# A change to a kernel

A Trainium2 kernel in Tile. Each change is traced through the code before it is run; then its result is given, and at the end why.

## The inputs

From the reference program:

~~~python
D_MODEL = 1024
BATCH = 1
SEQ = 512
DEPTH = 2
DEC_BATCH = 8
DEC_SEQ = 1
PAST_LEN = 4096
PAGE_SIZE = 128
N_EVEN = (DEPTH + 1) // 2
N_ODD = DEPTH // 2
CONV_W = 4
CHUNK = 64
EPS = 1e-6
GDN_HEADS = 8
GDN_DK = 128
GDN_DV = 128
GDN_KW = GDN_HEADS * GDN_DK
GDN_VW = GDN_HEADS * GDN_DV
GDN_CONV_DIM = 2 * GDN_KW + GDN_VW
GLA_HEADS = 4
GLA_DK = D_MODEL // 2 // GLA_HEADS
GLA_DV = D_MODEL // GLA_HEADS
GLA_KW = GLA_HEADS * GLA_DK
GLA_VW = GLA_HEADS * GLA_DV
GLA_RANK = 16
GLA_TAU = 16.0
SSD_DI = 2 * D_MODEL
SSD_P = 64
SSD_HEADS = SSD_DI // SSD_P
SSD_N = 128
SSD_G = 4
SSD_CONV_DIM = SSD_DI + 2 * SSD_G * SSD_N
EVEN_SPLITS = (GDN_KW, GDN_KW, GDN_VW, GDN_VW, GDN_HEADS, GDN_HEADS, GLA_KW, GLA_KW, GLA_VW, GLA_VW, GLA_RANK)
EVEN_IN = sum(EVEN_SPLITS)
EVEN_OUT = GDN_VW + GLA_VW
ODD_SPLITS = (SSD_DI, SSD_CONV_DIM, SSD_HEADS)
ODD_IN = sum(ODD_SPLITS)
kernel_name = 'hybrid_gdn_gla_ssd_decode_step'
_first_inputs = setup_inputs
~~~

The reference program's inputs, by name, type and shape:

~~~text
x_prompt: float32 [1, 512, 1024]
x_sample: float32 [8, 1, 1024]
state_gdn_conv: float32 [1, 8, 3, 3072]
state_gdn: float32 [1, 8, 8, 128, 128]
state_gla: float32 [1, 8, 4, 128, 256]
state_ssd_conv: float32 [1, 8, 3, 3072]
state_ssd: float32 [1, 8, 32, 64, 128]
e_pre_g: float32 [1, 1024]
e_post_g: float32 [1, 1024]
e_w_in: float32 [1, 1024, 7200]
e_conv_w: float32 [1, 4, 3072]
e_conv_b: float32 [1, 3072]
gdn_a_log: float32 [1, 8]
gdn_dt_bias: float32 [1, 8]
gdn_norm_g: float32 [1, 128]
gla_w_lr: float32 [1, 16, 512]
gla_b_lr: float32 [1, 512]
gla_norm_g: float32 [1, 256]
e_w_out: float32 [1, 2048, 1024]
o_pre_g: float32 [1, 1024]
o_post_g: float32 [1, 1024]
o_w_in: float32 [1, 1024, 5152]
ssd_conv_w: float32 [1, 4, 3072]
ssd_conv_b: float32 [1, 3072]
ssd_dt_bias: float32 [1, 32]
ssd_a_log: float32 [1, 32]
ssd_d: float32 [1, 32]
ssd_norm_g: float32 [1, 2048]
o_w_out: float32 [1, 2048, 1024]
~~~

## The kernel

This version passes the check below. Parts that the changes do not touch are left out, as marked.

~~~python
from contextlib import ExitStack
import concourse.bass as bass
import concourse.tile as tile
from concourse import mybir
from concourse._compat import with_exitstack
from concourse.masks import make_identity
F32 = mybir.dt.float32
F32R = mybir.dt.float32r
BF16 = mybir.dt.bfloat16
U8 = mybir.dt.uint8
AF = mybir.ActivationFunctionType
ALU = mybir.AluOpType
MULT, ADD, SUB, MIN, MAX, POW = ALU.mult, ALU.add, ALU.subtract, ALU.min, ALU.max, ALU.pow
P = 128
D = 1024
NK = D // P
TP = 512
NS = 8
T = TP + NS
HALF = (slice(0, 256), slice(256, T))
GROUPS = ((0, 1), (2, 3, 4))
C = 128
NC = TP // C
EPS = 1e-6
GH = 8
LH = 4
SH = 32
SG = 4
E_K, E_V, E_GG, E_B, E_A = 1024, 2048, 3072, 4096, 4104
E_LQ, E_LK, E_LV, E_LG, E_LR = 4112, 4624, 5136, 6160, 7184
O_X, O_B, O_C, O_DT = 2048, 4096, 4608, 5120
DKS = float(128 ** -0.5)
POOL_SPLIT = ((0, 8), (5, 8), (3, 8), (0, 8))
NXR = 2
PSET = ()
HEADN = 2
HEADT = ("dec", 2)
BG = 10
WARM = 17
AT = (2, 4, 6, 6, 7)
WEN = "dp"
STAGE = ("st", 4)
FINE = 0
SLOW = (3, 4)
SQD = ((0, 0), (1, 0), (2, 0), (3, 0))
SHARE = ((0, 0),(1,0), (2, 0), (3, 0), (4, 0)), ((0, 0), (2, 0))
LAST = (5, {7: ("dec", 2), 6: ("st",), 5: ("mix",)}), (4, {7: ("dec", 2), 6: ("st",)})
ALIAS = {}
# ... lines 49 to 58 left out
    state_ssd: bass.AP,
    e_pre_g: bass.AP,
    e_post_g: bass.AP,
    e_w_in: bass.AP,
    e_conv_w: bass.AP,
    e_conv_b: bass.AP,
    gdn_a_log: bass.AP,
    gdn_dt_bias: bass.AP,
    gdn_norm_g: bass.AP,
    gla_w_lr: bass.AP,
    gla_b_lr: bass.AP,
    gla_norm_g: bass.AP,
    e_w_out: bass.AP,
    o_pre_g: bass.AP,
    o_post_g: bass.AP,
    o_w_in: bass.AP,
    ssd_conv_w: bass.AP,
    ssd_conv_b: bass.AP,
    ssd_dt_bias: bass.AP,
    ssd_a_log: bass.AP,
    ssd_d: bass.AP,
    ssd_norm_g: bass.AP,
    o_w_out: bass.AP,
    y_prompt: bass.AP,
    y_sample: bass.AP,
    gdn_conv_p: bass.AP,
    gdn_p: bass.AP,
    gla_p: bass.AP,
    ssd_conv_p: bass.AP,
    ssd_p: bass.AP,
    gdn_conv_s: bass.AP,
    gdn_s: bass.AP,
    gla_s: bass.AP,
    ssd_conv_s: bass.AP,
    ssd_s: bass.AP,
):
    nc = tc.nc
    act, dve, pool, pe = nc.scalar, nc.vector, nc.gpsimd, nc.tensor
    dma = nc.sync.dma_start
    cst = ctx.enter_context(tc.tile_pool(name="cst", bufs=1))
    wrk = ctx.enter_context(tc.tile_pool(name="wrk", bufs=1))
    drm = ctx.enter_context(tc.tile_pool(name="drm", bufs=1, space=bass.MemoryType.DRAM))
    psm = ctx.enter_context(tc.tile_pool(name="psm", bufs=1, space=bass.MemoryType.PSUM))
    BUFS = {
        "raw": 2, "w": 5, "ua": 16, "ub": 16, "kq": 8, "ap": 8, "vg": 8, "f1": 4, "pre": 3, "inv": 4, "ch": 5, "of": 4, "dec": 5, "hp": 1, "tail": 1, "kqg": 2, "sg": 2,
        "st": 2, "sb": 1, "smc": 6, "smp": 4, "sms": 9, "jk": 1, "c5": 4, "c2": 1, "jd": 1, "nss": 1, "nrs": 1, "ors": 3, "smt": 1, "s1": 3, "u1": 2, "s2": 2, "sp": 1, "row": 2,
    }
    PBUFS = {"pj": 2, "po": 2, "pr": 2, "px": 1, "ps": 1}
    uid = [0]
    def sb(shape, dt=F32, tag="f1"):
        uid[0] += 1
        return wrk.tile(shape, dt, name=f"{tag}_{uid[0]}", tag=tag, bufs=BUFS[tag])
    def const(shape, name, dt=F32):
        return cst.tile(shape, dt, name=name)
    def bank(tag):
        uid[0] += 1
        tag = ALIAS.get(tag, tag)
        return psm.tile([P, 512], F32, name=f"{tag}_{uid[0]}", tag=tag, bufs=PBUFS[tag])
    def scratch(shape, name):
        return drm.tile(shape, F32, name=name)
    def c4(ap):
        return ap.rearrange("p (c t) -> p c t", c=NC)
    def bc3(ap, n):
        return ap.unsqueeze(2).to_broadcast([ap.shape[0], ap.shape[1], n])
    def tt(eng, out, a, b, op):
        eng.tensor_tensor(out, a, b, op=op)
    def stt(out, a, s, b, op0, op1):
        dve.scalar_tensor_tensor(out, a, s, b, op0=op0, op1=op1)
    def chunk(c):
        return slice(c * C, (c + 1) * C)
    def chunk_sums(out, src):
        for c in range(NC):
            dve.tensor_tensor_scan(out[:, chunk(c)], ones[0:src.shape[0], :], src[:, chunk(c)], 0.0, op0=MULT, op1=ADD)
    def load_rows(main, extra, tags, between=None):
        rows = []
        for i in range(NC + 1):
            if i == 2 and between:
                between()
            src = main[i * P:(i + 1) * P, :] if i < NC else extra
            rows.append([])
            for q in range(2):
                xt = sb([P, TP], tag=tags[2 * i + q])[0:src.shape[0], :]
                dma(xt, src[:, q * TP:(q + 1) * TP])
                rows[i].append(xt)
        return rows
    def load_w(w, row0, col0):
        raw = sb([P, NK, P], tag="raw")
        dma(raw, w[row0:row0 + D, col0:col0 + P].rearrange("(k p) c -> p k c", p=P))
        return raw
    def xblock(rows, i, k):
        return rows[i][k // 4][:, (k % 4) * P:(k % 4 + 1) * P]
# ... lines 150 to 164 left out
    def early():
        dma(grow, e_pre_g[0].rearrange("(t f) -> t f", f=P))
        first.append(load_w(e_w_in[0], 0, E_K))
# ... lines 168 to 189 left out
    def load_wk(w, ks, col0):
        raw = sb([P, NK, P], tag="raw")
        for h in range(2):
            src = w[ks[4 * h] * P:(ks[4 * h] + 4) * P, col0:col0 + P]
            dma(raw[:, 4 * h:4 * h + 4], src.rearrange("(k p) c -> p k c", p=P))
        return raw
# ... lines 196 to 201 left out
    PJ = ["pj", "pj"]
    def split_w(raw, tag="w", parts=1, fine=None):
        out = []
        for r in range(parts):
# ... lines 206 to 208 left out
            wl = sb([P, n, P], F32R, tag="sb" if tag == "mix" else tag)
            if fine:
                for k, eng in ((slice(0, 4), fine[0]), (slice(4, 8), fine[1])):
                    act.activation(wh[:, k], rv[:, k], AF.Copy)
                    norms.append(eng.tensor_tensor(wl[:, k], rv[:, k], wh[:, k].bitcast(F32), op=SUB))
                return [(wh[:, k, :], wl[:, k, :]) for k in range(NK)]
            act.activation(wh, rv, AF.Copy)
            n_, m_ = POOL_SPLIT[3 if phase[0] == 0 and bg else phase[0]]
            m_ = m_ * n // NK if (nsplit[0] % 10 in PSET if PSET and phase[0] == 2 else n_ and nsplit[0] % n_ == n_ - 1) else 0
            for eng, k in ((dve, slice(0, n - m_)), (pool, slice(n - m_, n))):
                if k.start < k.stop:
                    tt(eng, wl[:, k], rv[:, k], wh[:, k].bitcast(F32), SUB)
            out += [(wh[:, k, :], wl[:, k, :]) for k in range(n)]
        nsplit[0] += 1
        return out
    def project_half(wts, rhs, b):
        ps = bank(PJ[npj[0] % len(PJ)])[:, 0:HALF[b].stop - HALF[b].start]
        npj[0] += 1
        for k in range(NK):
            uh, ul = rhs[k]
            wh, wl = wts[k]
            pe.matmul(ps, wh, uh[b], start=(k == 0), stop=False)
            pe.matmul(ps, wh, ul[b], start=False, stop=False)
            i0 = pe.matmul(ps, wl, uh[b], start=False, stop=(k == NK - 1))
        lastmm[:] = [i0.ins]
        return ps
    def project(wts, rhs):
        return [project_half(wts, rhs, b) for b in range(2)]
    def split_tile(tag):
        if tag == "u":
            return sb([P, 256], F32R, tag="ua"), sb([P, T - 256], F32R, tag="ub")
        t = sb([P, T], F32R, tag=tag)
        return t[:, HALF[0]], t[:, HALF[1]]
    def tick():
        for _ in range(BG):
            if bg and next(bg[0], None) is None:
                bg.pop(0)
    def drain():
        while bg:
            if next(bg[0], None) is None:
                bg.pop(0)
    def proj(w, col0, rhs, row0=0):
        tick()
        return project(split_w(load_w(w, row0, col0)), rhs)
    def hsl(ap, b):
        return ap[:, HALF[b]]
    def rsqrt_cols(out, ssum, scale, eps):
        pool.tensor_scalar(out, ssum, scale, eps, op0=MULT, op1=ADD)
        return pool.tensor_tensor(out, out, nhalf[0:out.shape[0], 0:out.shape[1]], op=POW)
    def norm_turn(rows, out, gain, tags, shared=False):
        ss = sb([P, NC + 1, 2], tag="nss")
        rs = sb([P, NC + 1], tag="nrs")
        u = [(split_tile("u"), split_tile(tags[k])) for k in range(NK)]
        def scales(c):
            n = P if c < NC else NS
            for q in range(2):
                if shared and q == 0:
                    junk = sb([P, TP], BF16, tag="dec")
                    dve.scalar_tensor_tensor(junk[0:n, :], rows[c][q], 1.0 / D, rows[c][q], op0=MULT, op1=MULT, accum_out=ss[0:n, c, q:q + 1])
                elif (c, q) in SQD:
                    dve.scalar_tensor_tensor(out[c][q], rows[c][q], 1.0 / D, rows[c][q], op0=MULT, op1=MULT, accum_out=ss[0:n, c, q:q + 1])
                else:
                    junk = sb([P, TP], BF16, tag="jk")
                    act.activation(junk[0:n, :], rows[c][q], AF.Square, scale=1.0 / 32.0, accum_out=ss[0:n, c, q:q + 1])
            if shared and c in SLOW:
                tt(pool, rs[0:n, c:c + 1], ss[0:n, c, 0:1], ss[0:n, c, 1:2], ADD)
                pool.tensor_scalar(rs[0:n, c:c + 1], rs[0:n, c:c + 1], 1.0, EPS, op0=MULT, op1=ADD)
            else:
                stt(rs[0:n, c:c + 1], ss[0:n, c, 0:1], EPS, ss[0:n, c, 1:2], ADD, ADD)
            norms.append(pool.tensor_tensor(rs[0:n, c:c + 1], rs[0:n, c:c + 1], nhalf[0:n, 0:1], op=POW))
        def half(b, between={}):
# ... lines 280 to 282 left out
            for q in range(2):
                for c in GROUPS[b]:
                    dve.tensor_scalar(out[c][q], rows[c][q], rs[0:rows[c][q].shape[0], c:c + 1], None, op0=MULT)
            for k in range(NK):
                ps = bank(("po", "pr")[k % 2 if shared else b])
                for i, c in enumerate(GROUPS[b]):
                    n = P if c < NC else NS
                    pe.transpose(ps[:, i * P:i * P + n], xblock(out, c, k), ident[0:n, 0:n])
                pv = ps[:, 0:HALF[b].stop - HALF[b].start]
                uh, ul = u[k]
                i1 = act.activation(uh[b], pv, AF.Copy, scale=gain(k))
                i2 = dve.scalar_tensor_tensor(ul[b], pv, gain(k), uh[b].bitcast(F32), op0=MULT, op1=SUB)
                for f in between.get(k, ()):
                    with tc.issue_after(i1.ins), tc.issue_after(i2.ins):
# ... lines 297 to 303 left out
    WE = {"pp": (pool, pool), "dp": (dve, pool), "dd": (dve, dve), "pd": (pool, dve)}[WEN]
# ... lines 305 to 308 left out
    xri = [0]
    sm = sb([P, T], tag="smt")
    for b in range(2):
        for i, dst in ((0, xrs[0][:, 3:3 + T]), (1, sm)):
# ... lines 313 to 322 left out
    vhalf = const([P, nv], "vhalf")
    act.activation(vhalf, vps[:, 2 * P:2 * P + nv], AF.Copy, scale=0.5)
    cvw = [const([P, 120], f"cvw{j}") for j in range(2)]
    for j in range(2):
        act.activation(cvw[j], vps[:, j * P:j * P + 120], AF.Copy, scale=0.5)
    start.close()
    def vec(nm, i=0, half=False):
        t = vhalf if half else vcol
        return t[:, voff[nm] + i:voff[nm] + i + 1]
# ... lines 332 to 353 left out
    def conv_history(state, cw, name):
        hp = sb([P, 24, NS], tag="hp")
        for g in range(3):
            rows = sb([24, D], tag="st")
            dma(rows, state[0, :, :, g * D:(g + 1) * D].rearrange("b i f -> (b i) f"))
            ps = bank("ps")
            for t in range(8):
                pe.transpose(ps[:, t * 24:(t + 1) * 24], rows[:, t * P:(t + 1) * P], ident[0:24, 0:24])
            pv = ps[:, 0:192].rearrange("p (t b i) -> p t b i", t=8, b=NS)
            dst = hp[:, g * 8:(g + 1) * 8, :]
            tmp = sb([P, 8, NS], tag="sms")
            for i in range(3):
                w = bc3(cw[:, i * 24 + g * 8:i * 24 + (g + 1) * 8], NS)
                if i == 0:
                    tt(dve, dst, pv[:, :, :, 0], w, MULT)
                else:
                    tt(dve, tmp, pv[:, :, :, i], w, MULT)
                    tt(dve, dst, dst, tmp, ADD)
        return hp
    def conv(halves, j, cw, hp, tail, dst):
# ... lines 374 to 376 left out
        for b in range(2) if halves else ():
            act.activation(hsl(xr[:, 3:3 + T], b), halves[b], AF.Copy)
        act.activation(a, xr[:, 3:3 + T], AF.Identity, scale=cw[:, 72 + j:73 + j], bias=cw[:, 96 + j:97 + j])
        pool.tensor_copy(tail[:, :, j], xr[:, TP:TP + 11])
        for i in range(3):
            stt(a[:, 0:TP], xr[:, i:i + TP], cw[:, i * 24 + j:i * 24 + j + 1], a[:, 0:TP], MULT, ADD)
        tt(dve, a[:, TP:T], a[:, TP:T], hp[:, j, :], ADD)
        th = sb([P, T], tag="f1")
        act.activation(th, a, AF.Tanh)
        stt(dst, th, 1.0, a, ADD, MULT)
    def conv_states(tail, hist, out_p, out_s):
        dma(out_s[0, :, 0:2, :], hist[0, :, 1:3, :])
        for c0, n in ((0, 3), (3, 4), (7, 4)):
            ps = bank("ps")
            pe.transpose(ps[0:n * 24, 0:P], tail[:, c0:c0 + n].rearrange("p c t -> p (c t)"), ident)
            rows = sb([n * 24, P], tag="row")
            act.activation(rows, ps[0:n * 24, 0:P], AF.Copy)
            if c0 == 0:
                dma(out_p[0, 0].rearrange("c (t f) -> (c t) f", f=P), rows)
            else:
                for c in range(n):
                    dma(out_s[0, c0 - 3 + c, 2, :].rearrange("(t f) -> t f", f=P), rows[c * 24:(c + 1) * 24, :])
    def gate(halves, g=None):
        g = g or sb([P, T], tag="vg")
        th = sb([P, T], tag="f1")
        for b in range(2) if halves else ():
            act.activation(hsl(g, b), halves[b], AF.Copy)
        act.activation(th, g, AF.Tanh, scale=0.5)
        stt(g, th, 1.0, g, ADD, MULT)
        return g
    def conv_gate(w, cols, rhs, j, cw, hp, tail, dst, last):
# ... lines 408 to 413 left out
        for b in range(2):
            for i in range(2):
                ph = project_half(wts[i], rhs, b)
                act.activation(hsl(into[i], b), ph, AF.Copy)
        conv(None, j, cw, hp, tail, dst)
        return gate(None, into[1])
    def log_sigmoid(z_, tag):
        e_ = sb([P, T], tag=tag)
        w_ = sb([P, T], tag=tag)
        stt(e_, z_, -1.0, z_, MULT, MIN)
        act.activation(e_, e_, AF.Exp)
        dve.tensor_scalar(w_, e_, 1.0, None, op0=ADD)
        stt(e_, w_, -1.0, e_, ADD, SUB)
        act.activation(w_, w_, AF.Ln)
        tt(pool, w_, w_, e_, SUB)
        stt(z_, z_, 0.0, w_, MIN, SUB)
    wlr = sb([P, TP], tag="c2")
    pool.memset(wlr, 0.0)
    dma(wlr[64:80, :], gla_w_lr[0])
# ... lines 433 to 436 left out
    with tc.issue_after(i1.ins):
        act.activation(ea, gsc[:, 1:2], AF.Exp)
    dve.tensor_scalar(zg, zg, ea, None, op0=MULT)
    smg = sb([P, T], tag="ch")
    act.activation(smg, sm, AF.Copy)
# ... lines 442 to 446 left out
    dma(sdr[1], zg[32:40, TP:T])
    sbc = sb([P, 2, GH, NS], tag="c5")
    dma(sbc, sdr.unsqueeze(0).to_broadcast([P, 2, GH, NS]))
    ps = bank("pr")
    for c in range(NC):
        pe.transpose(ps[:, chunk(c)], smg[:, chunk(c)], ident)
    gcol = const([P, NC, GH], "gcol")
    beta = const([P, NC, GH], "beta")
    act.activation(gcol, c4(ps)[:, :, 32:40], AF.Copy)
    act.activation(beta, c4(ps)[:, :, 0:8], AF.Exp, scale=-1.0)
    dve.tensor_scalar(beta, beta, 1.0, None, op0=ADD)
    dve.reciprocal(beta, beta)
    ps = bank("pr")
# ... lines 460 to 462 left out
    neg = const([P, NC, GH], "neg")
    pv = ps[:, 0:32].rearrange("p (c h) -> p c h", c=NC)
    act.activation(glast, pv, AF.Exp)
    tt(dve, kdc, pv, gcol, SUB)
    act.activation(kdc, kdc, AF.Exp)
    act.activation(neg, gcol, AF.Exp)
    dve.tensor_scalar(neg, neg, -1.0, None, op0=MULT)
    sbeta = const([P, GH, NS], "sbeta")
    seg = const([P, GH, NS], "seg")
    act.activation(sbeta, sbc[:, 0], AF.Exp, scale=-1.0)
    dve.tensor_scalar(sbeta, sbeta, 1.0, None, op0=ADD)
    dve.reciprocal(sbeta, sbeta)
    act.activation(seg, sbc[:, 1], AF.Exp)
    with tc.issue_after(lastmm[0]), tc.issue_after(i1.ins):
        hpe = conv_history(state_gdn_conv, cvw[0], "hpe")
# ... lines 478 to 480 left out
    osm = sb([P, 16, NS], tag="c5")
# ... lines 482 to 484 left out
    skq = sb([P, GH, NS, 2], tag="c5")
    svg = sb([P, 2, GH, NS], tag="c5")
# ... lines 487 to 490 left out
        rb = sb([P, TP], tag="pre")
# ... lines 492 to 495 left out
        act.activation(dm, dm, AF.Exp, scale=-1.0)
# ... lines 497 to 508 left out
        ssk = sb([P, NC], tag="smp")
        rec = sb([P, NC], tag="smp")
        junk = sb([P, C], BF16, tag="jd")
# ... lines 512 to 530 left out
    def gdn_qk(h):
        kq[h] = sb([P, T], tag="kq"), sb([P, T], tag="kq")
        for m, col in ((0, E_K), (1, 0)):
            conv(proj(e_w_in[0], col + h * P, u0) if h + m else None, (8 if m == 0 else 0) + h, cvw[0], hpe, taile, kq[h][m])
            pool.tensor_copy(skq[:, h, :, m], kq[h][m][:, TP:T])
        gdn_matrices(h)
    def gdn_blocks(h0):
        n = 64
        ub = sb([P, 32, 32], tag="st")[0:n]
        dma(ub, udr[h0:h0 + 4].rearrange("h c b j t -> (h c b) j t"))
        mb = sb([P, 32, 32], tag="st")[0:n]
# ... lines 542 to 544 left out
        tmpb = sb([P, 32, 32], tag="sb")[0:n]
# ... lines 546 to 606 left out
            sos.append(sb([P, NC], tag="smc"))
# ... lines 608 to 618 left out
                us.append(sb([P, C], tag="u1"))
# ... lines 620 to 623 left out
                sn = sb([P, C], tag="s1")
# ... lines 625 to 631 left out
                junk = sb([P, 256], BF16, tag="jk")[:, 0:C]
# ... lines 633 to 635 left out
            r = sb([P, NC], tag="smc")
# ... lines 637 to 649 left out
    def gdn_samples(h0):
# ... lines 651 to 653 left out
        sq = sb([P, 3, 4, NS], tag="sms")
# ... lines 655 to 659 left out
        rk = sb([P, 3, 4, NS], tag="sms")
# ... lines 661 to 665 left out
        kn = sb([P, 4, NS], tag="sms")
        tt(dve, kn, kv, rk[:, 0], MULT)
        er = sb([P, 4, NS], tag="sms")
        tt(dve, er, seg[:, hs], rk[:, 0], MULT)
        oo = sb([P, 4, NS], tag="sms")
        kqw = skq[:, hs].rearrange("p h b m -> p (h b m)")
        for h in range(h0, h0 + 4):
            j = h - h0
            w0 = min(16 * j, 32)
            st = sb([P, NS, C], tag="st")
# ... lines 676 to 680 left out
            rows = sb([P, 256], tag="row")
# ... lines 682 to 687 left out
            uu = sb([P, NS], tag="sms")
# ... lines 689 to 691 left out
            t2 = sb([P, NS], tag="sms")
            tt(dve, oo[:, j], pv[:, :, 1], eb, MULT)
            tt(dve, t2, rk[:, 2, j], uu, MULT)
            tt(dve, oo[:, j], oo[:, j], t2, ADD)
            ps = bank("ps")
            pe.transpose(ps[0:NS, 0:P], uu, ident)
            ur = sb([NS, 256], tag="row")
            act.activation(ur[:, 0:P], ps[0:NS, 0:P], AF.Copy)
            ud = scratch([NS, P], f"ud{h}")
            dma(ud, ur[:, 0:P])
            ubc = sb([P, NS, C], tag="sb")
            dma(ubc, ud.unsqueeze(0).to_broadcast([P, NS, C]))
            tt(pool, st, st, bc3(eb, C), MULT)
            tt(dve, ubc, ubc, bc3(kn[:, j], C), MULT)
            tt(dve, st, st, ubc, ADD)
            dma(gdn_s[0, :, h].rearrange("b d e -> d b e"), st)
        tt(pool, sq[:, 0], oo, oo, MULT)
        ps = bank("ps")
        pe.matmul(ps[:, 0:n], ones, sq[:, 0].rearrange("p h b -> p (h b)"), start=True, stop=True)
        rr = sb([P, n], tag="sms")
        stt(rr, ps[:, 0:n], 1.0 / 128.0, rk[:, 1].rearrange("p h b -> p (h b)"), MULT, ADD)
        tt(pool, rr, rr, nhalf[:, 0:n], POW)
        tt(pool, oo, oo, rr.rearrange("p (h b) -> p h b", h=4), MULT)
        stt(osm[:, hs], oo, vec("gdng", 0, True), svg[:, 1, hs], MULT, MULT)
    def gla_decay(h):
        la = sb([P, T], tag="dec")
        for b in range(2):
            ps = bank("px")
            pv = ps[:, 0:HALF[b].stop - HALF[b].start]
            pe.matmul(pv, wlr[:, h * P:(h + 1) * P], hsl(sm, b), start=True, stop=True)
            act.activation(hsl(la, b), pv, AF.Identity, bias=vec("glab", h))
        log_sigmoid(la, "dec")
        dve.tensor_scalar(la, la, 1.0 / 16.0, None, op0=MULT)
        b_ = sb([P, TP], tag="dec")
        chunk_sums(b_, la[:, 0:TP])
        mid = c4(b_)[:, :, 63:64]
        e1 = sb([P, T], tag="dec")
        e2 = sb([P, T], tag="dec")
        tt(dve, c4(e2[:, 0:TP]), c4(b_), mid.to_broadcast([P, NC, C]), SUB)
        act.activation(e1[:, 0:TP], e2[:, 0:TP], AF.Exp)
        act.activation(e2[:, 0:TP], e2[:, 0:TP], AF.Exp, scale=-1.0)
        pool.memset(e1[:, TP:T], 1.0)
        pool.memset(e2[:, TP:T], 1.0)
        em = sb([P, NC], tag="smc")
        al = sb([P, NC], tag="smc")
        el = sb([P, NC], tag="smc")
        act.activation(em, c4(b_)[:, :, 63], AF.Exp)
        act.activation(al, c4(b_)[:, :, 127], AF.Exp)
        pool.tensor_copy(el, c4(e1[:, 0:TP])[:, :, 127])
        las = sb([P, NS], tag="smc")
        act.activation(las, la[:, TP:T], AF.Exp)
        return e1, e2, em, al, el, las
    def gla_head(h, dec):
# ... lines 745 to 747 left out
        for s in range(2):
# ... lines 749 to 754 left out
            for c in range(NC):
                pe.transpose(ps[:, chunk(c)], v_[:, chunk(c)], ident)
            vk = sb([P, NC, C], tag="ch")
            act.activation(vk, c4(ps), AF.Copy)
            vtok.append(vk)
        q_ = sb([P, T], tag="kqg")
        k_ = sb([P, T], tag="kqg")
        hv = proj(e_w_in[0], E_LQ + h * P, u0)
        for b in range(2):
            act.activation(hsl(q_, b), hv[b], AF.Copy, scale=DKS)
        tt(dve, q_, q_, e1, MULT)
        hv = proj(e_w_in[0], E_LK + h * P, u0)
# ... lines 767 to 772 left out
        for c in range(NC):
            pe.transpose(ps[:, chunk(c)], k_[:, chunk(c)], ident)
        kt = sb([P, NC, C], tag="ch")
        act.activation(kt, c4(ps), AF.Copy)
        ps = bank("pr")
        for c in range(NC):
            pe.matmul(ps[:, chunk(c)], k_[:, chunk(c)], q_[:, chunk(c)], start=True, stop=True)
        pm = sb([P, NC, C], tag="ch")
        pool.memset(pm, 0.0)
        dve.copy_predicated(pm, tri8.unsqueeze(1).to_broadcast([P, NC, P]), c4(ps))
        so = sb([P, NC], tag="smc")
        s_ = None
        pos = []
        for c in range(NC):
            cs = chunk(c)
            if c % 2 == 0:
                pos.append(bank("po"))
            po = pos[-1][:, (c % 2) * 256:(c % 2) * 256 + 256]
            if c:
                sp = sb([P, 256], tag="sp")
                pool.tensor_scalar(sp, s_, em[:, c:c + 1], 0.0, op0=MULT, op1=ADD)
            pd = bank("pr")
            for s in range(2):
                es = slice(s * P, (s + 1) * P)
                pe.matmul(pd[:, es], kt[:, c, :], vtok[s][:, c, :], start=True, stop=True)
            sn = sb([P, 256], tag="s2")
            act.activation(sn, pd[:, 0:256], AF.Copy, scale=el[:, c:c + 1])
            if c:
                stt(sn, s_, al[:, c:c + 1], sn, MULT, ADD)
            for s in range(2):
                es = slice(s * P, (s + 1) * P)
                pe.matmul(po[:, es], pm[:, c, :], vtok[s][:, c, :], start=True, stop=(c == 0))
                if c:
                    pe.matmul(po[:, es], q_[:, cs], sp[:, es], start=False, stop=True)
            s_ = sn
            junk = sb([P, 256], BF16, tag="jk")
            act.activation(junk, po, AF.Square, accum_out=so[:, c:c + 1])
        dma(gla_p[0, 0, h], s_)
        r = sb([P, NC], tag="smc")
        rsqrt_cols(r, so, 1.0 / 256.0, EPS)
        on = [sb([P, NC, C], tag="ch") for _ in range(2)]
        for g in range(2):
            for s in range(2):
                tt(dve, on[s][:, 2 * g:2 * g + 2, :], pos[g].rearrange("p (c s e) -> p c s e", c=2, s=2)[:, :, s, :],
                   bc3(r[:, 2 * g:2 * g + 2], C), MULT)
        for s in range(2):
            g = gate(proj(e_w_in[0], E_LG + h * 256 + s * P, u0))
            pool.tensor_copy(sg[:, 4 + s], g[:, TP:T])
            pt = bank("pr")
            for c in range(NC):
                pe.transpose(pt[:, chunk(c)], on[s][:, c, :], ident)
            of = sb([P, T], tag="of")[:, 0:TP]
            stt(of, pt, vec("glag", s, True), g[:, 0:TP], MULT, MULT)
            dma(odr[8 + 2 * h + s], of)
        ps = bank("ps")
        for s in range(2):
            pe.transpose(ps[0:NS, s * P:(s + 1) * P], sg[:, 2 + s], ident)
        vr = sb([NS, 256], tag="row")
        act.activation(vr, ps[0:NS, 0:256], AF.Copy)
        vd = scratch([NS, 256], f"vd{h}")
        dma(vd, vr)
        pq = bank("ps")
        for hb in range(2):
            b0 = hb * 4
            st = sb([P, 4, 256], tag="st")
            dma(st, state_gla[0, b0:b0 + 4, h].rearrange("b d e -> d b e"))
            vb = sb([P, 4, 256], tag="sb")
            dma(vb, vd[b0:b0 + 4].unsqueeze(0).to_broadcast([P, 4, 256]))
            for b in range(4):
                act.activation(st[:, b, :], st[:, b, :], AF.Copy, scale=las[:, b0 + b:b0 + b + 1])
                stt(st[:, b, :], vb[:, b, :], sg[:, 1, b0 + b:b0 + b + 1], st[:, b, :], MULT, ADD)
                pe.matmul(pq[b * 32:b * 32 + 32, hb * 256:hb * 256 + 256],
                          sg[:, 0, b0 + b:b0 + b + 1].to_broadcast([P, 32]), st[:, b, :], start=True, stop=True)
            dma(gla_s[0, b0:b0 + 4, h].rearrange("b d e -> d b e"), st)
        os_ = sb([P, 2, NS], tag="sms")
        rows = sb([P, TP], tag="sb")
        act.activation(rows, pq, AF.Copy)
# ... lines 850 to 852 left out
        act.activation(os_.rearrange("p s (r b) -> p r s b", r=2), pq.rearrange("p (r s b x) -> p r s b x", r=2, s=2, x=32)[:, :, :, :, 0], AF.Copy)
        sq = sb([P, 2, NS], tag="sms")
        tt(pool, sq, os_, os_, MULT)
        ps = bank("ps")
        for s in range(2):
            pe.matmul(ps[:, 0:NS], ones, sq[:, s, :], start=(s == 0), stop=(s == 1))
        rr = sb([P, NS], tag="sms")
        dve.tensor_scalar(rr, ps[:, 0:NS], 1.0 / 256.0, EPS, op0=MULT, op1=ADD)
        tt(pool, rr, rr, nhalf[:, 0:NS], POW)
        for s in range(2):
            tt(pool, os_[:, s, :], os_[:, s, :], rr, MULT)
            stt(osm[:, 8 + 2 * h + s], os_[:, s, :], vec("glag", s, True), sg[:, 4 + s], MULT, MULT)
    def gdn_pair(h0):
        heads = []
        for h in (h0, h0 + 1):
            vT = sb([P, T], tag="vg")
            g = conv_gate(e_w_in[0], (E_V + h * P, E_GG + h * P), u0, 16 + h, cvw[0], hpe, taile, vT, h == GH - 1)
            pool.tensor_copy(svg[:, 0, h], vT[:, TP:T])
            pool.tensor_copy(svg[:, 1, h], g[:, TP:T])
            heads.append((h, vT, g))
        gdn_chain(heads)
    def gdn_front(w):
        for h in range(4 * w, 4 * w + 4):
            if h == 4 * w + 2:
                dec = gla_decay(2 * w)
            gdn_qk(h)
        bg.append(gdn_blocks(4 * w))
        gla_head(2 * w, dec)
        drain()
# ... lines 882 to 896 left out
    lastsp = []
    def load_rhs(dr, smp, ks, tags, stage, m):
        rhs = [(split_tile(tags[j][0]), split_tile(tags[j][1])) for j in range(NK)]
        for b in range(2):
            n = HALF[b].stop - HALF[b].start
            for j in range(0, NK, m):
                k = ks[j]
                if k in kept:
                    for i in range(m) if b else ():
                        pool.tensor_copy(kept[k + i][:, TP:T], smp[:, k + i, :])
                    xs = [hsl(kept[k + i], b) for i in range(m)]
                else:
                    x_ = sb([P, m, 256 + NS], tag=stage)
                    dma(x_[:, :, 0:256], dr[k:k + m, :, b * 256:(b + 1) * 256].rearrange("k p t -> p k t"))
                    if b:
                        pool.tensor_copy(x_[:, :, 256:256 + NS], smp[:, k:k + m, :])
                    xs = [x_[:, i, 0:n] for i in range(m)]
                for i in range(m):
                    uh, ul = rhs[j + i]
                    i1 = act.activation(uh[b], xs[i], AF.Copy)
                    i2 = (pool if i % 2 else dve).tensor_tensor(ul[b], xs[i], uh[b].bitcast(F32), op=SUB)
        lastsp[:] = [i1.ins, i2.ins]
        for k in ks:
            kept.pop(k, None)
        return rhs
    def out_project(w, dr, smp, ks, gname, rtags, ptags, mid, add, ltags, share, last, done):
        late, lates = last
        part = []
        rhs = load_rhs(dr, smp, ks[0], rtags[0], *STAGE)
        with tc.issue_after(lastsp[0]), tc.issue_after(lastsp[1]):
            mid()
        wts = {}
        for i, b in [(i, b) for b in range(2) for i in range(2)] + [(i, b) for i in range(2, NK) for b in range(2)]:
            if b == 0:
                wts[i] = split_w(load_wk(w, ks[0], i * P), fine=(dve, pool) if i < FINE else None)
                part.append([t.bitcast(F32) for t in split_tile(ptags[i])])
            act.activation(part[i][b], project_half(wts[i], rhs, b), AF.Copy)
        rhs = load_rhs(dr, smp, ks[1], rtags[1], "dec", 2)
        rows = add()
        acc = sb([P, T], tag="ch")
        rs = sb([P, NC + 1], tag="ors")
        low, obs, wts, sqs, ogs, sums = {}, {}, {}, {}, {}, {}
        def column_sums(ps, at, src, b):
            for c in GROUPS[b]:
                n = P if c < NC else NS
                pe.matmul(ps[0:n, at + c:at + c + 1], src[:, c * P:c * P + n], ones[:, 0:1], start=True, stop=True)
        def parts_of(b):
            return ((P, slice(2 * b, 2 * b + 2)), (NS, slice(NC, NC + 1)))[0:1 + b]
        for i, b in [(i, b) for i in range(NK - late) for b in range(2)] + [(i, b) for b in range(2) for i in range(NK - late, NK)]:
# ... lines 946 to 956 left out
            act.activation(hsl(sqs[i], b), o, AF.Square)
            act.activation(hsl(ogs[i], b), o, AF.Copy, scale=vec(gname, i))
            for c in GROUPS[b]:
                n = P if c < NC else NS
# ... lines 961 to 970 left out
            if i == NK - 2:
                ps = bank("px")
                sums[b] = ps, sb([P, NC + 1], tag="ors")
                column_sums(ps, 0, acc, b)
                for n, cs in parts_of(b):
                    dve.tensor_scalar(sums[b][1][0:n, cs], ps[0:n, cs], 1.0 / D, EPS, op0=MULT, op1=ADD)
            if i == NK - 1:
                ps, base = sums[b]
                column_sums(ps, 8, sqs[i], b)
                for n, cs in parts_of(b):
                    stt(rs[0:n, cs], ps[0:n, cs.start + 8:cs.stop + 8], 1.0 / D, base[0:n, cs], MULT, ADD)
                    tt(pool, rs[0:n, cs], rs[0:n, cs], nhalf[0:n, cs], POW)
                for q in range(2):
                    for c in GROUPS[b]:
                        n = P if c < NC else NS
                        if (c, q) in share:
                            act.activation(low[c], low[c], AF.Copy, scale=rs[0:n, c:c + 1])
                            tt(pool, rows[c][0], low[c], rows[c][0], ADD)
                        else:
                            stt(rows[c][q], obs[c][0:n, :] if q else low[c], rs[0:n, c:c + 1], rows[c][q], MULT, ADD)
                done(b, rows, low)
    hdr = scratch([T, D], "hdr")
    def next_layer(b, rows, low):
        for c in GROUPS[b]:
            n = P if c < NC else NS
            nrm[c][0] = low[c]
            for q in range(2):
                dma(hdr[c * P:c * P + n, q * TP:(q + 1) * TP], rows[c][q])
        turn(b, rows)
    RT = ["pre"] * 3 + ["inv"] * 4 + ["of"] * 3
    nrm = [[None, None] for c in range(NC + 1)]
    turns = []
    def turn(b, rows):
        if not turns:
            for c in range(NC + 1):
                n = P if c < NC else NS
                nrm[c][1] = sb([P, TP], tag="ap")[0:n, :]
            turns.append(norm_turn(rows, nrm, lambda k: vec("opre", k), ["u"] * (NK - 1) + ["smt"]))
        turns[0][1](b)
    hpo = []
    def after_gdn():
        gdn_samples(4)
        conv_states(taile, state_gdn_conv, gdn_conv_p, gdn_conv_s)
        hpo.append(conv_history(state_ssd_conv, cvw[1], "hpo"))
    phase[0] = 1
    out_project(e_w_out[0], odr, osm, ((0, 1, 2, 3, 8, 9, 10, 11), (4, 5, 6, 7, 12, 13, 14, 15)), "epost",
                ([("u", "u")] * NK, [("kq", "ap")] * 4 + [("vg", "vg")] * 4), ["kq"] * 4 + ["ap"] * 4,
                after_gdn, lambda: load_rows(x_prompt[0], x_sample[:, 0, :], RT),                ["kq"] * 4 + ["of"], SHARE[0], LAST[0], next_layer)
    u1 = turns[0][0]
    PJ.append("px")
    phase[0] = 2
    hpo = hpo[0]
    nsplit[0] = HEADN
    wsm1 = sb([P, NK, P], tag="raw")
    pool.memset(wsm1, 0.0)
    dma(wsm1[:, :, 0:32], o_w_in[0, :, O_DT:O_DT + 32].rearrange("(k p) c -> p k c", p=P))
    z2 = sb([P, T], tag="ch")
    za = sb([P, T], tag="ch")
    wts = [split_w(wsm1), split_w(load_w(o_w_in[0], 0, O_B)), split_w(load_w(o_w_in[0], 0, O_C), *HEADT)]
    for b in range(2):
        for i in range(3):
            ph = project_half(wts[i], u1, b)
            if i == 0:
                dve.tensor_scalar(hsl(z2, b), ph, gsc[:, 2:3], -1.0, op0=ADD, op1=MULT)
            else:
                act.activation(hsl(xrs[(xri[0] + i - 1) % NXR][:, 3:3 + T], b), ph, AF.Copy)
    log_sigmoid(z2, "pre")
    sd = sb([P, T], tag="ch")
    ea1 = const([P, 1], "ea1")
    with tc.issue_after(i1.ins):
        act.activation(ea1, gsc[:, 3:4], AF.Exp)
    pool.memset(sd, 0.0)
    dve.tensor_scalar(sd[0:32, :], z2[0:32, :], -1.0, None, op0=MULT)
    dve.tensor_scalar(za[0:32, :], z2[0:32, :], ea1[0:32, :], None, op0=MULT)
    chunk_sums(sd[32:64, 0:TP], za[0:32, 0:TP])
    act.activation(sd[32:64, TP:T], za[0:32, TP:T], AF.Exp)
    ldr = scratch([SH, TP], "ldr")
    dma(ldr, sd[32:64, 0:TP])
    s2d = scratch([2, 2, 16, NS], "s2d")
    for m in range(2):
        for hh in range(2):
            dma(s2d[hh, m], sd[m * 32 + hh:m * 32 + 32:2, TP:T])
    lay1 = sb([P, TP], tag="c2")
    sc2 = lay1[:, 256:512].rearrange("p (m j b) -> p m j b", m=2, j=16)
    for hh in range(2):
        dma(sc2[hh * 64:(hh + 1) * 64], s2d[hh].unsqueeze(0).to_broadcast([64, 2, 16, NS]))
    ps = bank("pr")
    for c in range(NC):
        pe.transpose(ps[:, chunk(c)], sd[:, chunk(c)], ident)
    dtl = lay1[:, 0:256].rearrange("p (c h) -> p c h", c=NC)
    act.activation(dtl, c4(ps)[:, :, 0:64], AF.Copy)
    lamc = dtl[:, :, 32:64]
    ps = bank("pr")
    pe.matmul(ps[:, 0:256], last1, dtl.rearrange("p c h -> p (c h)"), start=True, stop=True)
    pv = ps[:, 0:256].rearrange("p (c h) -> p c h", c=NC)[:, :, 32:64]
    slast = sb([P, NC, SH], tag="c5")
    xdc = sb([P, NC, SH], tag="c5")
    act.activation(slast, pv, AF.Exp)
    tt(dve, xdc, pv, lamc, SUB)
    act.activation(xdc, xdc, AF.Exp)
    tailo = sb([P, 11, 24], tag="tail")
    ysm = sb([P, 16, NS], tag="c5")
    zsm = sb([P, 16, NS], tag="c5")
    def sample_norm(g):
        gs = slice(4 * g - 4, 4 * g + 4)
        tt(pool, ysm[:, gs], ysm[:, gs], zsm[:, gs], MULT)
        sq = sb([P, 2, 4, NS], tag="sms")
        yv = ysm[:, gs].rearrange("p (g j) b -> p g j b", g=2)
        tt(pool, sq, yv, yv, MULT)
        sr = sb([P, 2, NS], tag="sms")
        dve.reduce_sum(sr, sq.rearrange("p g j b -> p g b j"), axis=mybir.AxisListType.X)
        ps = bank("ps")
        pe.matmul(ps[:, 0:16], ones, sr.rearrange("p g b -> p (g b)"), start=True, stop=True)
        rr = sb([P, 16], tag="sms")
        dve.tensor_scalar(rr, ps[:, 0:16], 0.25 / 512.0, EPS, op0=MULT, op1=ADD)
        tt(pool, rr, rr, nhalf[:, 0:16], POW)
        for i in range(2):
            for j in range(4):
                pr = 4 * (g - 1 + i) + j
                stt(ysm[:, pr], ysm[:, pr], vec("ssdg", pr, True), rr[:, i * NS:(i + 1) * NS], MULT, MULT)
    left = []
    def ssd_group(g):
        bcm = [sb([P, T], tag="kq") for _ in range(2)]
        for m, col in ((0, O_B), (1, O_C)):
            conv(proj(o_w_in[0], col + g * P, u1) if g else None, 16 + 4 * m + g, cvw[1], hpo, tailo, bcm[m])
        b_, c_ = bcm
        ps = bank("pr")
        for c in range(NC):
            pe.transpose(ps[:, chunk(c)], b_[:, chunk(c)], ident)
        btk = sb([P, NC, C], tag="kqg")
        act.activation(btk, c4(ps), AF.Copy)
        ps = bank("po")
        for c in range(NC):
            pe.matmul(ps[:, chunk(c)], b_[:, chunk(c)], c_[:, chunk(c)], start=True, stop=True)
        cbm = sb([P, NC, C], tag="kqg")
        tt(dve, cbm, c4(ps), tri, MULT)
        ps = bank("ps")
        for m in range(2):
            pe.transpose(ps[0:NS, m * P:(m + 1) * P], bcm[m][:, TP:T], ident)
        br = sb([NS, 256], tag="row")
        act.activation(br, ps[0:NS, 0:256], AF.Copy)
        bd = scratch([2, NS, P], f"bd{g}")
        for m in range(2):
            dma(bd[m], br[:, m * P:(m + 1) * P])
        bcb = [[sb([P, 4, P], tag="inv") for _ in range(2)] for _ in range(2)]
        for m in range(2):
            for q in range(2):
                dma(bcb[m][q], bd[m:m + 1, 4 * q:4 * q + 4].to_broadcast([P, 4, P]))
        def samples(j, x_):
            pr = 4 * g + j
            h0 = 2 * pr
            st = sb([P, NS, P], tag="st")
            dma(st, state_ssd[0, :, h0:h0 + 2].rearrange("b h p n -> (h p) b n"))
            xds = sb([P, NS], tag="sms")
            tt(pool, xds, x_[:, TP:T], sc2[:, 0, pr, :], MULT)
            tmp = sb([P, NS, P], tag="sb")
            for q in range(2):
                tt(pool, tmp[:, 4 * q:4 * q + 4], bcb[0][q], bc3(xds[:, 4 * q:4 * q + 4], P), MULT)
            tt(pool, st, st, bc3(sc2[:, 1, pr, :], P), MULT)
            tt(dve, st, st, tmp, ADD)
            dma(ssd_s[0, :, h0:h0 + 2].rearrange("b h p n -> (h p) b n"), st)
            ys = sb([P, NS], tag="sms")
            for b in range(NS):
                junk = sb([P, C], BF16, tag="jd")
                dve.scalar_tensor_tensor(junk, st[:, b], 1.0, bcb[1][b // 4][:, b % 4], op0=MULT, op1=MULT, accum_out=ys[:, b:b + 1])
            stt(ysm[:, pr], x_[:, TP:T], dcol[:, pr:pr + 1], ys, MULT, ADD)
        yt, xd, gts = [], [], []
        for j in range(4):
            pr = 4 * g + j
            h0 = 2 * pr
            x_ = sb([P, T], tag="kq")
            gt = conv_gate(o_w_in[0], (O_X + pr * P, pr * P), u1, pr, cvw[1], hpo, tailo, x_, pr == 15)
            pool.tensor_copy(zsm[:, pr], gt[:, TP:T])
            gts.append(gt)
            ps = bank("pr")
            for c in range(NC):
                pe.transpose(ps[:, chunk(c)], x_[:, chunk(c)], ident)
            sh = [P, NC, 2, 64]
            xdt = sb([P, NC, 2, 64], tag="ch")
            px = ps.rearrange("p (c h e) -> p c h e", c=NC, h=2)
            na = 4 if j == 3 else 0
            for c in range(na):
                for hh in range(2):
                    act.activation(xdt[:, c, hh], px[:, c, hh], AF.Copy, scale=dtl[:, c, h0 + hh:h0 + hh + 1])
            if na < NC:
                tt(dve, xdt[:, na:], px[:, na:], dtl[:, na:, h0:h0 + 2].unsqueeze(3).to_broadcast([P, NC - na, 2, 64]), MULT)
            xd.append(sb([P, NC, P], tag="ap"))
            tt(pool, xd[j].rearrange("p c (h e) -> p c h e", h=2), xdt,
               xdc[:, :, h0:h0 + 2].unsqueeze(3).to_broadcast(sh), MULT)
            po = bank("po")
            for hh in range(2):
                h = h0 + hh
                rb = sb([P, TP], tag="dec")
                dma(rb, ldr[h:h + 1, :].to_broadcast([P, TP]))
                for c in range(NC):
                    dve.tensor_scalar(rb[:, chunk(c)], rb[:, chunk(c)], lamc[:, c, h:h + 1], 0.0, op0=SUB, op1=MIN)
                act.activation(rb, rb, AF.Exp)
                tt(dve, c4(rb), c4(rb), cbm, MULT)
                for c in range(NC):
                    pe.matmul(po[hh * 64:hh * 64 + 64, chunk(c)], xdt[:, c, hh, :], rb[:, chunk(c)], start=True, stop=True)
            yt.append(sb([P, T], tag="of"))
            y = yt[j][:, 0:TP]
            stt(y, x_[:, 0:TP], dcol[:, pr:pr + 1], po, MULT, ADD)
            if g < SG - 1:
                samples(j, x_)
            else:
                left.append(lambda j=j, x_=x_: samples(j, x_))
        hs = []
        s_ = None
        h0 = 8 * g
        for c in range(NC):
            ps = bank("pr")
            for j in range(4):
                pe.matmul(ps[:, j * P:(j + 1) * P], btk[:, c, :], xd[j][:, c, :], start=True, stop=True)
            sn = sb([P, 512], tag="ap")
            if c:
                sh = [P, 8, 64]
                tt(pool, sn.rearrange("p (h e) -> p h e", h=8), s_.rearrange("p (h e) -> p h e", h=8),
                   slast[:, c, h0:h0 + 8].unsqueeze(2).to_broadcast(sh), MULT)
                tt(dve, sn, sn, ps, ADD)
            else:
                act.activation(sn, ps, AF.Copy)
            s_ = sn
            hs.append(sn)
        ps = bank("pr")
        for j in range(4):
            pe.transpose(ps[:, j * P:(j + 1) * P], s_[:, j * P:(j + 1) * P], ident)
        so = sb([P, 4, P], tag="ch")
        act.activation(so, ps.rearrange("p (j n) -> p j n", j=4), AF.Copy)
        dma(ssd_p[0, 0, h0:h0 + 8].rearrange("(j h) p n -> (h p) j n", h=2), so)
        acc = sb([P, TP], tag="ch")
        for j in range(4):
            pr = 4 * g + j
            y = yt[j][:, 0:TP]
            gt = gts[j]
            el = sb([P, TP], tag="pre")
            for hh in range(2):
                dma(el[hh * 64:hh * 64 + 64, :], ldr[2 * pr + hh:2 * pr + hh + 1, :].to_broadcast([64, TP]))
            act.activation(el, el, AF.Exp)
            pi = bank("po")
            for c in range(1, NC):
                pe.matmul(pi[:, chunk(c)], hs[c - 1][:, j * P:(j + 1) * P], c_[:, chunk(c)], start=True, stop=True)
            tt(dve, el[:, C:TP], pi[:, C:TP], el[:, C:TP], MULT)
            tt(dve, y[:, C:TP], y[:, C:TP], el[:, C:TP], ADD)
# ... lines 1215 to 1222 left out
        for c in range(NC):
            pe.matmul(ps[:, c:c + 1], acc[:, chunk(c)], ones[:, 0:1], start=True, stop=True)
        rc = sb([P, NC], tag="smc")
        dve.tensor_scalar(rc, ps[:, 0:NC], 0.25 / 512.0, EPS, op0=MULT, op1=ADD)
        tt(pool, rc, rc, nhalf[:, 0:NC], POW)
        dg = sb([P, NC, C], tag="dec")
        tt(dve, dg, ident.unsqueeze(1).to_broadcast([P, NC, C]), bc3(rc, C), MULT)
        rs = bank("ps")
        for c in range(NC):
            pe.matmul(rs[:, chunk(c)], ones, dg[:, c, :], start=True, stop=True)
        for j in range(4):
            y = yt[j][:, 0:TP]
            stt(y, y, vec("ssdg", 4 * g + j, True), rs, MULT, MULT)
            if g < SG - 1:
                dma(ydr[4 * g + j], y)
# ... lines 1238 to 1247 left out
    def after_ssd():
        for f in left:
            f()
        conv_states(tailo, state_ssd_conv, ssd_conv_p, ssd_conv_s)
    def finish(b, rows, low):
        for c in GROUPS[b]:
            dst = y_prompt[0, c * P:(c + 1) * P, :] if c < NC else y_sample[:, 0, :]
            for q in range(2):
                dma(dst[:, q * TP:(q + 1) * TP], rows[c][q])
# ... lines 1257 to 1260 left out
_INS = [
# ... lines 1262 to 1266 left out
_OUTS = [
# ... lines 1268 to 1271 left out
def kernel(**inputs):
    import numpy as _np
    import concourse.bacc as _bacc
    import concourse.tile as _tile
    from concourse import mybir as _mybir
    from concourse.bass_utils import run_bass_kernel_spmd as _run
    nc = _bacc.Bacc("TRN2", target_bir_lowering=False, num_devices=1)
    arrays, args = {}, []
    for name in _INS:
        a = _np.ascontiguousarray(inputs[name])
        arrays[f"in_{name}_dram"] = a
        args.append(nc.dram_tensor(f"in_{name}_dram", a.shape, _mybir.dt.from_np(a.dtype), kind="ExternalInput").ap())
    for i, shape in enumerate(_OUTS):
        args.append(nc.dram_tensor(f"out_{i}_dram", shape, F32, kind="ExternalOutput").ap())
# ... lines 1286 to 1290 left out
~~~

## The check

Each version is built for the chip and then run in the instruction-level simulator with its race detector on. The run must end, and the outputs must be finite and agree with the reference within bounds. A version can fail by a data race, a semaphore race, a deadlock, NaN or inf, wrong values, a read of memory that it has not written, or a refusal by the build. The simulator fills memory that was never written with NaN and refuses most reads of bytes that still belong to an earlier tile. Tile gives a tile its slot at its first write; tiles of one tag take their slots in the order in which the code first writes them, while other ready work may be reordered; a deadlock over slots is found when the kernel is built.

## Change 1, to the kernel above

~~~diff
--- before.py
+++ after.py
@@ -101,7 +101,7 @@
     psm = ctx.enter_context(tc.tile_pool(name="psm", bufs=1, space=bass.MemoryType.PSUM))
     BUFS = {
         "raw": 2, "w": 5, "ua": 16, "ub": 16, "kq": 8, "ap": 8, "vg": 8, "f1": 4, "pre": 3, "inv": 4, "ch": 5, "of": 4, "dec": 5, "hp": 1, "tail": 1, "kqg": 2, "sg": 2,
-        "st": 2, "sb": 1, "smc": 6, "smp": 4, "sms": 9, "jk": 1, "c5": 4, "c2": 1, "jd": 1, "nss": 1, "nrs": 1, "ors": 3, "smt": 1, "s1": 3, "u1": 2, "s2": 2, "sp": 1, "row": 2,
+        "st": 2, "sb": 1, "smc": 6, "smp": 4, "sms": 9, "jk": 1, "c5": 5, "c2": 1, "jd": 1, "nss": 1, "nrs": 1, "ors": 3, "smt": 1, "s1": 3, "u1": 2, "s2": 2, "sp": 1, "row": 2,
     }
     PBUFS = {"pj": 2, "po": 2, "pr": 2, "px": 1, "ps": 1}
     uid = [0]
@@ -1066,7 +1066,9 @@
     slast = sb([P, NC, SH], tag="c5")
     xdc = sb([P, NC, SH], tag="c5")
     act.activation(slast, pv, AF.Exp)
-    tt(dve, xdc, pv, lamc, SUB)
+    nlam = sb([P, NC, SH], tag="c5")
+    dve.tensor_scalar(nlam, lamc, -1.0, None, op0=MULT)
+    tt(dve, xdc, pv, nlam, ADD)
     act.activation(xdc, xdc, AF.Exp)
     tailo = sb([P, 11, 24], tag="tail")
     ysm = sb([P, 16, NS], tag="c5")
@@ -1126,13 +1128,14 @@
             tmp = sb([P, NS, P], tag="sb")
             for q in range(2):
                 tt(pool, tmp[:, 4 * q:4 * q + 4], bcb[0][q], bc3(xds[:, 4 * q:4 * q + 4], P), MULT)
-            tt(pool, st, st, bc3(sc2[:, 1, pr, :], P), MULT)
+            for b in range(NS):
+                act.activation(st[:, b], st[:, b], AF.Copy, scale=sc2[:, 1, pr, b:b + 1])
             tt(dve, st, st, tmp, ADD)
             dma(ssd_s[0, :, h0:h0 + 2].rearrange("b h p n -> (h p) b n"), st)
             ys = sb([P, NS], tag="sms")
-            for b in range(NS):
-                junk = sb([P, C], BF16, tag="jd")
-                dve.scalar_tensor_tensor(junk, st[:, b], 1.0, bcb[1][b // 4][:, b % 4], op0=MULT, op1=MULT, accum_out=ys[:, b:b + 1])
+            for q in range(2):
+                tt(pool, tmp[:, 4 * q:4 * q + 4], bcb[1][q], st[:, 4 * q:4 * q + 4], MULT)
+            dve.reduce_sum(ys, tmp, axis=mybir.AxisListType.X)
             stt(ysm[:, pr], x_[:, TP:T], dcol[:, pr:pr + 1], ys, MULT, ADD)
         yt, xd, gts = [], [], []
         for j in range(4):
@@ -1163,9 +1166,8 @@
                 rb = sb([P, TP], tag="dec")
                 dma(rb, ldr[h:h + 1, :].to_broadcast([P, TP]))
                 for c in range(NC):
-                    dve.tensor_scalar(rb[:, chunk(c)], rb[:, chunk(c)], lamc[:, c, h:h + 1], 0.0, op0=SUB, op1=MIN)
-                act.activation(rb, rb, AF.Exp)
-                tt(dve, c4(rb), c4(rb), cbm, MULT)
+                    act.activation(rb[:, chunk(c)], rb[:, chunk(c)], AF.Exp, bias=nlam[:, c, h:h + 1])
+                stt(rb, rb, 1.0, cbm.rearrange("p c t -> p (c t)"), MIN, MULT)
                 for c in range(NC):
                     pe.matmul(po[hh * 64:hh * 64 + 64, chunk(c)], xdt[:, c, hh, :], rb[:, chunk(c)], start=True, stop=True)
             yt.append(sb([P, T], tag="of"))
~~~

### Trace

1. Hunks in order.
 - BUFS: tag `c5` goes from 4 to 5 slots.
 - `nlam` [P,4,32], tag `c5`, is written as -lamc by VectorE. `xdc` becomes pv + nlam, with pv still in PSUM bank `pr`.
 - `samples`: the pool multiply of `st` by `sc2[:, 1, pr]` becomes eight ScalarE copies with a [P,1] scale. The eight accumulating `scalar_tensor_tensor` ops on `jd` become two pool multiplies into `tmp` (tag `sb`) and one `reduce_sum` into `ys`.
 - Decay matrix: subtract, clamp at 0, `Exp`, multiply by `cbm` become four biased `Exp` calls and one `stt` with MIN 1.0 then MULT.

2. Slots of `c5`. Printed tiles in order of first write: `sbc`, `osm`, `skq`, `svg`, `slast`, `nlam`, `xdc`, `ysm`, `zsm`. The first four fill four slots and `slast` takes the fifth. `nlam`, `xdc`, `ysm` and `zsm` reuse the slots of the even layer. Does any of those need a tile that is still to be read? `sbc` ends at `act.activation(seg, sbc[:, 1], AF.Exp)`. `skq` and `svg` end in `gdn_samples(4)`, and `osm` ends in the even `out_project`; all of this is issued before the odd layer. Five tiles are then live together in five slots, so neither a stall nor an overwrite follows.

3. Space. The slot is 4*32*4 = 512 bytes, as `skq` (8*8*2*4) also needs, so growth is 512 bytes. The printed tags of `wrk` come to about 202,400 bytes: for example `w` 5*4096, `ua` 16*1024, `ub` 16*1056, `kq`, `ap` and `vg` 8*2080 each, `st` 2*4224. About 208 KiB, 212,992 bytes, is usable. Constants such as `ident`, `ones`, `tri`, two `xrs` rows of at least 2092 bytes and `cvw` add several KiB, but their declarations are partly left out. The total cannot be formed. A small risk stays open.

4. `nlam` values. `lamc = dtl[:, :, 32:64]` is written by `act.activation(dtl, c4(ps)[:, :, 0:64], AF.Copy)` before the negation. The input is [P,4,32] in SBUF with a row step of 64, and the output has the same shape. `tt(dve, xdc, pv, nlam, ADD)` has one PSUM input and one SBUF input, within the one-PSUM-input limit on VectorE. pv + (-lam) equals pv - lam exactly.

5. Scaling of `st`. For b = 0, `st[:, 0]` is [P,128] and the scale `sc2[:, 1, pr, 0:1]` is [P,1]; b = 4 and b = 7 have the same form. The old broadcast multiplied the same row by the same value. `sc2` is a view of `lay1`, filled by two DMAs of 64 partitions each, so all 128 partitions are covered. The in-place ScalarE write follows `dma(st, ...)` and precedes `tt(dve, st, st, tmp, ADD)`; both orders are tracked data dependencies for Tile.

6. Second use of `tmp`. The first pass writes tmp[:,0:4] and tmp[:,4:8] from `bcb[0]`, and the VectorE add reads all eight rows. The second pass overwrites them from pool with bcb[1][0]*st[:,0:4] and bcb[1][1]*st[:,4:8]. Could pool overwrite before the add has read? The same tile is written again, which gives a WAR edge on the add; the new operand `st` is also the output of that add. `reduce_sum` over X turns [P,8,128] into [P,8], the shape of `ys`, with the old sums over n in fp32. The output DMA of `st` and the pool reads are both reads. `tmp` holds the single `sb` slot longer, but everything from the add until its last read needs only `st`, `bcb` and `ys`. No slot cycle is visible. For g = 3, the deferred calls read the four `inv` tiles as before.

7. Pool neighbours. The Trainium skill warns that a Pool instruction reading partitions another Q7 core wrote needs a wait. Here each pool op reads and writes the same partitions, and `st` reaches pool from VectorE by a semaphore.

8. Biased `Exp`. `rb` has the DMA row lam_t on every partition, and the bias `nlam[:, c, h:h + 1]` is [P,1]. The skill gives func(scale*in + bias), so the result is exp(lam_t - lam_s). For c = 0 the slice is 0:128, for c = 2 it is 256:384, for c = 3 it is 384:512; all 512 columns are written. `cbm.rearrange("p c t -> p (c t)")` is contiguous [P,512], matching `rb`.

9. Equality of the clamp. Before: exp(min(x,0)). Now: min(exp(x),1). They agree for real x, and even exp = inf gives 1, which is then multiplied by a finite `cbm` that is zero where t < s. So no inf survives `stt`. The question is whether the `Exp` itself overflows.

10. Size of x. `z2` is -(raw+bias), and after `log_sigmoid` it is -softplus(raw+bias) = -dt. `za` is z2*exp(a_log), so each step of the sum is -dt*A and lam falls through a chunk. On partition s = 127 and column t = 0, x is the sum of 127 steps of dt*A, positive. fp32 exp overflows beyond about 88.7, so a mean dt*A above about 0.70 in one head is enough. dt = 0.1 with A = 16 gives 1.6*127 = 203; dt = 0.69 with A = 1 gives 88 at the edge. The input generator is not printed, but usual ranges for `ssd_dt_bias` and `ssd_a_log` over 32 heads would put some head beyond the limit.

11. Effect. The removed `op0=SUB, op1=MIN` with 0.0 was what kept the `Exp` argument at or below zero. Now ScalarE would write inf to the upper part of `rb` before the MIN. The outputs stay finite and right. The fault would therefore be an inf on the way, if the simulator objects to a nonfinite result of an instruction.

12. Weighing. Slots, shapes, operand rules, values and ordering close. Two things stay open: the unclamped `Exp`, which probably overflows in a strongly decaying head, and 512 bytes in a nearly full SBUF. The first is the more probable failure. Forecast: inf arises in `rb` at the biased `Exp`, with a pass possible if the inputs decay mildly or only outputs are tested for finiteness.

Verdict before the run: it produces NaN or inf (chance of passing: 45 in 100).

### Result

The version produced NaN or inf.

~~~text
NonfiniteError: dt.float32@dec_1624_9164_set:[[512, 128], [1, 128]]_acted has 38 nonfinite elements, 0.23193359375%
~~~

## Trying a fix

Steps 10 and 11 found it. `dec_1624` carries the tag of `rb`; row step 512, 128 partitions and 128 columns fit one chunk of the biased `Exp`. The 38 nonfinite elements are 0.2319% of 16,384. `MIN` at 1.0 comes too late; the argument needs its bound beforehand.

~~~diff
--- before.py
+++ after.py
@@ -1167,4 +1167,5 @@
                 dma(rb, ldr[h:h + 1, :].to_broadcast([P, TP]))
                 for c in range(NC):
+                    dve.tensor_scalar(rb[:, chunk(c)], rb[:, chunk(c)], lamc[:, c, h:h + 1], None, op0=MIN)
                     act.activation(rb[:, chunk(c)], rb[:, chunk(c)], AF.Exp, bias=nlam[:, c, h:h + 1])
                 stt(rb, rb, 1.0, cbm.rearrange("p c t -> p (c t)"), MIN, MULT)
~~~

The new line bounds lam_t by lam_s, so adding `nlam` gives min(lam_t - lam_s, 0) and `Exp` stays at or below 1. The biased `Exp` remains on ScalarE. No tile or byte is added; VectorE and ScalarE alternate on `rb` under tracked dependencies. The version already built, so slots are settled. The rewritten `samples` may not have run to its end before the error, which leaves a small risk of a hidden fault. Chance of passing: 91 in 100.

The patched version passed the check.

The run confirms that bounding `rb` by `lamc` before the biased `Exp` removes the inf; the patched version was not run on a chip. The patch cures the fault and keeps every line of the change. It gives up part of the aim: four VectorE instructions per head return before the `Exp`, and `MIN` with 1.0 in `stt` becomes redundant. No hunk was tested alone.

## Why change 1 failed

The deciding rule, no nonfinite value in the result of a ScalarE activation even between instructions, comes from the message. Before the change, `op0=SUB, op1=MIN` against 0.0 held each exponent at or below 0.

By the code the next `stt` takes MIN with 1.0, so inf becomes 1 and outputs should be unharmed on a chip: checker only (not run). The Trainium skill has exp overflow far on the positive side; a result of inf, or of any finite value above 1, becomes 1 there.

The trace in hindsight. The forecast was right, and by the real cause. Steps 9 to 11 decided it. Two details of the steps are false, without effect on the forecast. Step 2 says it lists the `c5` tiles by first write, but two pairs stand in the order of their `sb()` calls instead: `zsm` is first written by `pool.tensor_copy(zsm[:, pr], gt[:, TP:T])`, before `samples` writes `ysm`, and among the printed lines `skq` is written before `osm`. The five odd-layer tiles still have five slots. Step 11 places the inf in the upper part of `rb`, but with s on partitions and t on columns it is the part with t < s, below the diagonal.

Step 10 rested on a guess about input ranges, and step 9 on the zeros of `tri`, whose declaration is left out; the outputs' finiteness does not need those zeros, since MIN already gives 1. The results settle the overflow and that the checker objects to an intermediate inf. They also settle the doubt of step 3: the simulator ran, so the extra 512 bytes fitted. The rewritten `samples` of steps 5 and 6 stands unchanged in the patched version, which passed, as do `nlam` and the fifth `c5` slot.

To carry over. When a clamp on the argument of `Exp` is moved to a clamp on its result, bound the largest argument over the unused triangle too, because this check rejected an inf that ScalarE wrote, although the next instruction would have removed it.
